# A change to a kernel

A Trainium2 kernel in raw Bass. Each change is traced through the code before it is run; then its result is given, and at the end why.

## The inputs

From the reference program:

~~~python
D_MODEL = 1024
BATCH = 1
SEQ = 256
DEPTH = 4
CHUNK = 64
N_MIXERS = 3
HEAD_DIM = 64
N_HEADS = D_MODEL // HEAD_DIM
FOX_BLOCK = 128
B_LEFT_CHUNKS = 8
REL_CLIP = 128
C_KV_HEADS = N_HEADS // 8
C_GROUP = N_HEADS // C_KV_HEADS
C_WINDOW = 128
C_LEFT_CHUNKS = C_WINDOW // CHUNK - 1
ROPE_THETA = 10000.0
D_FF = 2816
CONV_WIDTH = 3
PLE_DIM = 256
EPS = 1e-6
FORGET_BIAS = 4.0
N_A = (DEPTH + 2) // 3
N_B = (DEPTH + 1) // 3
N_C = DEPTH // 3
kernel_name = "hybrid_streaming_fox_relpos_swa_convffn"
_drawn_inputs = setup_inputs
def setup_inputs(seed: int = 0) -> dict:
    key = jax.random.key(seed)
    ks = jax.random.split(key, 24)
    f32 = jnp.float32
    D = D_MODEL
    nrm = lambda k, shape, s: jax.random.normal(k, shape, f32) * s
    gain = lambda k, shape: 1.0 + 0.05 * jax.random.normal(k, shape, f32)
    c_cols = D + 2 * C_KV_HEADS * HEAD_DIM
    return {
        "x": nrm(ks[0], (BATCH, SEQ, D), 1.0),
        "p": nrm(ks[1], (DEPTH, BATCH, SEQ, PLE_DIM), 1.0),
        "attn_norm": gain(ks[2], (DEPTH, D)),
        "w_in_a": nrm(ks[3], (N_A, D, 3 * D + N_HEADS), D ** -0.5),
        "b_f": FORGET_BIAS + 0.5 * jax.random.normal(ks[4], (N_A, N_HEADS), f32),
        "qn_a": gain(ks[5], (N_A, HEAD_DIM)),
        "kn_a": gain(ks[6], (N_A, HEAD_DIM)),
        "w_in_b": nrm(ks[7], (N_B, D, 3 * D), D ** -0.5),
        "rel_bias": nrm(ks[8], (N_B, 2 * REL_CLIP + 1, N_HEADS), 0.5),
        "qn_b": gain(ks[9], (N_B, HEAD_DIM)),
        "kn_b": gain(ks[10], (N_B, HEAD_DIM)),
        "w_in_c": nrm(ks[11], (N_C, D, c_cols), D ** -0.5),
        "sinks": nrm(ks[12], (N_C, N_HEADS), 0.5),
        "qn_c": gain(ks[13], (N_C, HEAD_DIM)),
        "kn_c": gain(ks[14], (N_C, HEAD_DIM)),
        "w_o": nrm(ks[15], (DEPTH, D, D), D ** -0.5),
        "ffn_norm": gain(ks[16], (DEPTH, D)),
        "w_up": nrm(ks[17], (DEPTH, D, 2 * D_FF), D ** -0.5),
        "conv_w": nrm(ks[18], (DEPTH, CONV_WIDTH, 2 * D_FF), CONV_WIDTH ** -0.5),
        "conv_b": nrm(ks[19], (DEPTH, 2 * D_FF), 0.01),
        "w_down": nrm(ks[20], (DEPTH, D_FF, D), D_FF ** -0.5),
        "ple_norm": gain(ks[21], (DEPTH, D)),
        "w_ple_gate": nrm(ks[22], (DEPTH, D, D), D ** -0.5),
        "w_ple_proj": nrm(ks[23], (DEPTH, PLE_DIM, D), PLE_DIM ** -0.5),
    }
def setup_inputs(seed=0):
    import zlib
    import numpy as np
    out = dict(_drawn_inputs(seed))
    spreads = {}
    factors = {'qn_a': 3.612,
     'kn_a': 4.14,
     'qn_b': 8.0,
     'kn_b': 8.0,
     'sinks': 8.0,
     'qn_c': 8.0,
     'kn_c': 8.0,
     'conv_b': 4.768,
     'ple_norm': 3.917}
    for name, (base, spread) in spreads.items():
        noise = np.random.default_rng([zlib.crc32(name.encode()), seed]).standard_normal(out[name].shape)
        drawn = base * np.exp(spread * noise) if base else spread * noise
        out[name] = __import__('jax').numpy.asarray(drawn.astype(out[name].dtype))
    for name, factor in factors.items():
        out[name] = (out[name] * factor).astype(out[name].dtype)
    return out
~~~

## The kernel

This version passes the check below. Parts that the changes do not touch are left out, as marked.

~~~python
from contextlib import ExitStack
import concourse.bass as bass
from concourse import mybir
import numpy as np
F32 = mybir.dt.float32
F32R = mybir.dt.float32r
ALU = mybir.AluOpType
ACT = mybir.ActivationFunctionType
AX = mybir.AxisListType
P = 128
D = 1024
SEQ = 256
DEPTH = 4
TT = SEQ // P
KC = D // P
HEADS = 16
HD = 64
# ... lines 18 to 26 left out
HALF = UNIT // 2
# ... lines 28 to 30 left out
ROW_UNITS = 4
DOWN_UNITS = FC // 2
DOWN_TAIL = 3
FIRST_IN, FIRST_O, FIRST_PLE, FIRST_UP, FIRST_DOWN, FIRST_GATE = [], [], [], [], [], []
# ... lines 35 to 49 left out
SEQUENCE = {m: [(0, 0), (1, 0), (0, 1), (1, 1)] + [(i, t) for i in range(2, len(b)) for t in range(TT)]
            for m, b in BLOCKS.items()}
FIRST_BLOCK = [sum(len(BLOCKS[m]) for m in MIXER[:i]) for i in range(DEPTH)]
ITEMS = {m: [s for s in SEQUENCE[m] if b[s[0]][0] != "v"] for m, b in BLOCKS.items()}
VS = {m: [s for s in SEQUENCE[m] if "v" in b[s[0]][0]] for m, b in BLOCKS.items()}
FIRST_ITEM = [sum(len(ITEMS[m]) for m in MIXER[:i]) for i in range(DEPTH)]
FIRST_V = [sum(len(VS[m]) for m in MIXER[:i]) for i in range(DEPTH)]
# ... lines 57 to 62 stand in the diff
STEP_PIECES = {FOX: {0: (8, 9), 1: (10, 11), 2: (12,), 3: (13,), 4: (14,), 5: (15,)}, SWA: {0: (3,)}}
STEP_PIECES[REL] = STEP_PIECES[FOX]
ITEMS_AFTER_PIECE = {FOX: {1: (2,), 3: (3,), 6: (4,), 7: (5,)}, SWA: {0: (2,), 1: (3,)}}
# ... lines 66 to 86 left out
class Chain:
    def __init__(self, engine, sem):
        self.engine, self.sem, self.n = engine, sem, 0
    def inc(self, ins):
        ins.then_inc(self.sem, 1)
        self.n += 1
    def wait(self):
        self.engine.wait_ge(self.sem, self.n)
def over_units(engine, first, count, body, peel=False):
# ... lines 96 to 103 left out
        for j in range(RING):
            call(j, i)
    for j in range(turns * RING, count):
# ... lines 107 to 130 stand in the diff
        p_hi = sb("p_hi", [P, 2, SEQ], F32R)
# ... lines 132 to 137 stand in the diff
        nmax = sb("nmax", [P, 2, HEADS])
        den = sb("den", [P, 2, HEADS])
        esink = sb("esink", [P, 2, HEADS])
        bf = sb("bf", [HEADS, 2])
# ... lines 142 to 158 left out
        v_hi = sb("v_hi", [P, TT, D], F32R)
        v_lo = sb("v_lo", [P, TT, D], F32R)
        pT_hi = sb("pT_hi", [P, 2, 2, 3 * P], F32R)
        pT_lo = sb("pT_lo", [P, 2, 2, 3 * P], F32R)
        qn = sb("qn", [P, 3, 512])
        with ExitStack() as only_fox:
            fz = sb("fz", [HEADS, SEQ], F32, only_fox)
            fe = sb("fe", [HEADS, SEQ], F32, only_fox)
            fmin = sb("fmin", [HEADS, SEQ], F32, only_fox)
# ... lines 168 to 180 left out
        sq = tok_row[:, 0:512]
        sc_tok = tok_row[:, 512:512 + 4 * 3 * P].rearrange("p (b n) -> p b n", b=4)
        sc_gain = gain[:, 0:2 * 3 * P].rearrange("p (b n) -> p b n", b=2)
        def sc(m, h):
            slot = h % SC[m]
            return sc_tok[:, slot, :] if slot < 4 else sc_gain[:, slot - 4, :]
        psum = ctx.enter_context(nc.psum_tensor("bank", [P, 8, 512], F32))
        bank = [psum[:, i, :] for i in range(8)]
        acc, aux = bank[:4], bank[4:]
# ... lines 190 to 197 left out
        def in_bank(i, t):
            return acc[2 * t + i] if i < 2 else acc[2 + t] if i == 3 else acc[t]
        def item_bank(m, i):
            if m == SWA and i >= 4:
                return acc[i - 4]
            return aux[i - 2] if 2 <= i < 4 else aux[2 + i % 2]
        def rstd_count(L, i):
            return FIRST_ITEM[L] + RSTD_ORDER[MIXER[L]].index(i) + 1
        def value_bank(pair):
            return aux[2 + pair % 2]
        def pt_bank(h):
            return acc[2 + h % 2]
# ... lines 210 to 212 left out
        o_banks = [acc[0], acc[1], aux[0], aux[1]]
        ple_banks = [aux[2], aux[3], acc[2], acc[3]]
        def row_bank(n, t, b):
            return (o_banks if n % 3 == 1 else acc)[2 * t + b]
        raw_landed = [sem(f"raw_landed{i}") for i in range(RAW)]
# ... lines 218 to 228 stand in the diff
        p_landed = sem("p_landed")
        rel_landed = [sem("rel_landed0"), sem("rel_landed1")]
        stored = [sem("stored0"), sem("stored1")]
        sink_ready = sem("sink_ready")
        wf_hi_ready = sem("wf_hi_ready")
        wf_zero = sem("wf_zero")
        wf_ready = sem("wf_ready")
        zero_ready = sem("zero_ready")
# ... lines 237 to 242 stand in the diff
        hT_ready = sem("hT_ready")
        half_done = sem("half_done")
        tile_done = sem("tile_done")
        in_done = sem("in_done")
        sq_ready = sem("sq_ready")
        hsum_ready = sem("hsum_ready")
        hrstd_ready = sem("hrstd_ready")
        raw_ready = sem("raw_ready")
# ... lines 251 to 256 left out
        v_hi_ready = sem("v_hi_ready")
# ... lines 258 to 260 left out
        f_done = sem("f_done")
        f_z = sem("f_z")
# ... lines 263 to 297 left out
        dve_own = sem("dve_own")
# ... lines 299 to 316 left out
        def item_cols(m, n):
            return item_heads(m, ITEMS[m][n][0]) * HD
# ... lines 319 to 324 left out
        block = ctx.enter_context(nc.Block())
        @block.sync
# ... lines 327 to 337 stand in the diff
            with sp.Fori(1, turns) as i:
                for j in range(RAW):
                    sp.wait_ge(lo_ready, i * RAW + (j - RAW + 1))
                    sp.dma_start(w_raw[:, j, :], weights[i * RAW + j]).then_inc(raw_landed[j], 16)
            for g in range(turns * RAW, 2 * UNITS):
                sp.wait_ge(lo_ready, g - RAW + 1)
                sp.dma_start(w_raw[:, g % RAW, :], weights[g]).then_inc(raw_landed[g % RAW], 16)
            for t in range(TT):
                for b in range(2):
                    c = slice(b * 512, (b + 1) * 512)
                    sp.wait_ge(x_ready, 4 * (3 * DEPTH - 1) + 2 * t + b + 1)
                    sp.dma_start(out[t * P:(t + 1) * P, c], x[:, t, c]).then_inc(stored[t], 16)
            for t in range(TT):
                sp.wait_ge(stored[t], 32)
        @block.scalar
        def _(act):
            own = Chain(act, act_own)
            def split_hi(u, slot, half, first=False, halves=(0, 1)):
                for q in halves:
                    raw, loads = half(q)
                    act.wait_ge(raw_landed[raw], loads * 16)
                    if not first and q == halves[0]:
                        act.wait_ge(unit_used, u - (RING - 1))
                    nc.scalar.activation(w_hi[:, slot, q * HALF:(q + 1) * HALF], w_raw[:, raw, :], ACT.Copy).then_inc(hi_ready, 1)
# ... lines 362 to 371 left out
            def square(n, t):
                for b in range(2):
                    c = slice(b * 512, (b + 1) * 512)
                    if n:
                        act.wait_ge(x_ready, 4 * (n - 1) + 2 * t + b + 1)
                    else:
                        act.wait_ge(x_landed[2 * t + b], 16)
                    ins = nc.scalar.activation(tok[:, t, c], x[:, t, c], ACT.Square, scale=D ** -0.5,
                                               accum_out=ssq[:, t, b:b + 1])
                ins.then_inc(ssq_ready, 1)
            def round_hT(n, t, parts=(0, 1)):
# ... lines 383 to 389 stand in the diff
                                                       ACT.Copy, scale=gain0[:, k:k + 1])
                        ins.then_inc(hT_hi_ready, 1)
                        continue
                    nc.scalar.activation(hT_hi[:, 4 * b:4 * b + 4, t * P:(t + 1) * P],
                                         row_bank(n, t, b)[:, :].rearrange("p (c s) -> p c s", c=4),
                                         ACT.Copy).then_inc(hT_hi_ready, 1)
            def sigmoids(L, t):
                for b in range(2):
                    wait_tile(act, 3 * L + 2, t, b)
                    nc.scalar.activation(tok[:, t, b * 512:(b + 1) * 512], acc[2 * t + b][:, :],
                                         ACT.Sigmoid).then_inc(sg_ready, 1)
            def norm(n, units, before=None, between=None):
# ... lines 402 to 412 left out
                round_hT(n, 0)
# ... lines 414 to 418 left out
                if between:
                    split_next(units[-1])
                    between()
                    round_hT(n, 1)
# ... lines 423 to 438 stand in the diff
                m = MIXER[L]
                item0, v0 = FIRST_ITEM[L], FIRST_V[L]
                def copy_items(*items):
                    for i in items:
# ... lines 443 to 446 left out
                        nc.scalar.activation(hi[:, c:c + k, t * P:(t + 1) * P],
                                             item_bank(m, i)[:, 0:k * P].rearrange("p (c s) -> p c s", c=k),
                                             ACT.Copy, scale=1.0 if m == SWA else item_gain(L, i)).then_inc(qkT_hi_ready, 1)
                def evacuate_item(i):
                    blk, t = ITEMS[m][i]
                    n, cols = item0 + i, item_cols(m, i)
                    src = in_bank(blk, t)
# ... lines 454 to 463 stand in the diff
                                v_hi[:, t, 0:256].rearrange("p (h c d) -> p h c d", c=2, d=HD)[:, :, twice, :],
                                src[:, P:2 * P].rearrange("p (h d) -> p h d", d=HD), ACT.Copy)
                        ins.then_inc(v_hi_ready, 1)
                def evacuate_v(j):
# ... lines 468 to 474 stand in the diff
                    own.wait()
                    own.inc(nc.scalar.activation(fe[:], fe[:], ACT.Exp, scale=-1.0))
                    own.wait()
                    nc.scalar.activation(fe[:], fe[:], ACT.Ln, bias=1.0).then_inc(f_ln, 1)
                def round_cum():
                    act.wait_ge(cum_sum, L // 3 + 1)
                    act.wait_ge(cum_zero, 1)
                    nc.scalar.activation(cum[HD:HD + HEADS, :], fz[:], ACT.Copy)
                    nc.scalar.activation(cum[0:HEADS, :], fz[:], ACT.Copy).then_inc(cum_hi_ready, 1)
# ... lines 484 to 553 left out
                def round_o(pair):
# ... lines 555 to 559 left out
                    for e in range(2):
                        r = slice(e * HD, (e + 1) * HD)
                        ins = nc.scalar.activation(hT_hi[r, pair, :], value_bank(pair)[r, e * SEQ:(e + 1) * SEQ], ACT.Copy)
# ... lines 563 to 650 left out
        def _(dve):
            own = Chain(dve, dve_own)
            def split_lo(u, slot, half, halves=(0, 1)):
                for q in halves:
                    dve.wait_ge(hi_ready, u * 2 + (q + 1))
                    cols = slice(q * HALF, (q + 1) * HALF)
                    nc.vector.tensor_tensor(w_lo[:, slot, cols], w_raw[:, half(q)[0], :], w_hi[:, slot, cols].bitcast(F32),
                                            ALU.subtract).then_inc(lo_ready, 1)
# ... lines 659 to 666 left out
            def add_tile(n, t):
                for b in range(2):
                    c = slice(b * 512, (b + 1) * 512)
                    wait_tile(dve, n - 1, t, b)
                    nc.vector.tensor_tensor(x[:, t, c], x[:, t, c], row_bank(n, t, b)[:, :], ALU.add).then_inc(x_ready, 1)
            def add_gated(L, t):
                for b in range(2):
                    c = slice(b * 512, (b + 1) * 512)
# ... lines 675 to 677 left out
                        dve.wait_ge(pp_second, 2 * (L + 1))
                    own.inc(nc.vector.tensor_tensor(tok[:, t, c], tok[:, t, c], pp[:, t, c], ALU.mult))
                    own.wait()
# ... lines 681 to 693 stand in the diff
                for b in parts:
                    dve.wait_ge(hT_hi_ready, 4 * n + 2 * t + b + 1)
                    if n == 0:
                        for k in range(4 * b, 4 * b + 4):
                            part = (slice(None), k, slice(t * P, (t + 1) * P))
                            ins = nc.vector.scalar_tensor_tensor(hT_lo[part], row_bank(0, t, b)[:, (k - 4 * b) * P:(k - 4 * b + 1) * P],
                                                                 gain0[:, k:k + 1], hT_hi[part].bitcast(F32), ALU.mult, ALU.subtract)
                        ins.then_inc(hT_ready, 1)
                        continue
                    part = (slice(None), slice(4 * b, 4 * b + 4), slice(t * P, (t + 1) * P))
                    nc.vector.tensor_tensor(hT_lo[part], row_bank(n, t, b)[:, :].rearrange("p (c s) -> p c s", c=4),
                                            hT_hi[part].bitcast(F32), ALU.subtract).then_inc(hT_ready, 1)
            def norm(n, units, add, between=None):
# ... lines 707 to 717 left out
                else:
# ... lines 719 to 721 left out
                    rest_hT(n, 0)
                    split_next(units[-2])
                    add(1)
                if between:
                    split_next(units[-1])
                    normalise(n, 1)
                    between()
                    rest_hT(n, 1)
                else:
# ... lines 731 to 751 stand in the diff
                m = MIXER[L]
                item0, v0 = FIRST_ITEM[L], FIRST_V[L]
                def sum_item(i):
                    n, cols = item0 + i, item_cols(m, i)
                    dve.wait_ge(sq_ready, n + 1)
# ... lines 757 to 760 left out
                    nc.vector.reduce_sum(hsum[:, n % 4, 0:cols // HD],
                                         sq[:, 0:cols].rearrange("p (h d) -> p h d", d=HD),
                                         axis=AX.X).then_inc(hsum_ready, 1)
                def turn_item(i):
                    n, cols = item0 + i, item_cols(m, i)
                    blk, t = ITEMS[m][i]
                    heads = cols // HD
                    which = 0 if BLOCKS[m][blk][0] == "q" else 1
                    dve.wait_ge(raw_ready, n + 1)
                    if which:
                        item = qn[:, n % 3, 0:cols].rearrange("p (h d) -> p h d", d=HD)
                        dve.wait_ge(hrstd_ready, rstd_count(L, i))
                        nc.vector.tensor_tensor(item, item, hrstd[:, n % 2, 0:heads].unsqueeze(2).to_broadcast([P, heads, HD]),
                                                ALU.mult).then_inc(qn_scaled, 1)
# ... lines 775 to 779 left out
                    halves = lambda a: a.rearrange("p (h a d) -> p h a d", a=2, d=HD // 2)
                    src, dst, table = halves(qn[:, n % 3, 0:cols]), halves(rope_s[:, i % 2, 0:cols]), rtab[:, which, 1, t, :]
                    for a in range(2):
                        ins = nc.vector.tensor_tensor(dst[:, :, a, :], src[:, :, 1 - a, :],
                                                      table[:, (1 - a) * HD // 2:(2 - a) * HD // 2].unsqueeze(1)
                                                      .to_broadcast([P, heads, HD // 2]), ALU.mult)
                    if i < 4:
                        ins.then_inc(rope_s_ready, 1)
# ... lines 788 to 792 left out
                    own.wait()
                    nc.vector.tensor_tensor(qn[:, n % 3, 0:cols], rope_c[:, 0:cols], rope_s[:, i % 2, 0:cols],
                                            ALU.add).then_inc(qn_ready, 1)
                def rest_items(*items):
                    for i in items:
# ... lines 798 to 802 left out
                        src = item_bank(m, i)[:, 0:k * P].rearrange("p (c s) -> p c s", c=k)
                        if m == SWA:
                            ins = nc.vector.tensor_tensor(lo[part], src, hi[part].bitcast(F32), ALU.subtract)
                        else:
                            ins = nc.vector.scalar_tensor_tensor(lo[part], src, item_gain(L, i), hi[part].bitcast(F32),
                                                                 ALU.mult, ALU.subtract)
                        ins.then_inc(qkT_ready, 1)
                def rest_v(j):
                    blk, t = VS[m][j]
                    kind, c, _ = BLOCKS[m][blk]
                    src = in_bank(blk, t)
# ... lines 814 to 820 stand in the diff
                            ins = nc.vector.tensor_tensor(at(v_lo), src[:, P:2 * P].rearrange("p (h d) -> p h d", d=HD),
                                                          at(v_hi).bitcast(F32), ALU.subtract)
# ... lines 823 to 828 stand in the diff
                    nc.vector.tensor_tensor(fz[:], aux[1][0:HEADS, 0:SEQ], fmin[:], ALU.add).then_inc(f_z, 1)
                def gate_sum():
                    k = L // 3
                    own.inc(nc.vector.tensor_scalar(fmin[:], fz[:], 0.0, None, ALU.min))
                    own.wait()
                    dve.wait_ge(f_ln, k + 1)
                    nc.vector.tensor_tensor_scan(fz[:], fmin[:], fe[:], 0.0, ALU.add, ALU.subtract).then_inc(cum_sum, 1)
                def rest_cum():
                    dve.wait_ge(cum_hi_ready, L // 3 + 1)
                    for r in (HD + CUM_LO, CUM_LO):
                        ins = nc.vector.tensor_tensor(cum[r:r + HEADS, :], fz[:], cum[0:HEADS, :].bitcast(F32), ALU.subtract)
                    ins.then_inc(cum_ready, 1)
# ... lines 841 to 930 left out
                def rest_o(pair):
                    dve.wait_ge(o_hi_ready, PAIRS * L + pair + 1)
                    for e in range(2):
                        r = slice(e * HD, (e + 1) * HD)
                        ins = nc.vector.tensor_tensor(hT_lo[r, pair, :], value_bank(pair)[r, e * SEQ:(e + 1) * SEQ],
# ... lines 936 to 1003 left out
                def up_unit(u, slot, half, k):
# ... lines 1005 to 1009 left out
                    nc.vector.tensor_tensor(both_c[:], up_banks(L, slot)[:, :, 0:SEQ], cross_c[:], ALU.add).then_inc(up_sum, 1)
# ... lines 1011 to 1013 left out
                    for tap in (1, 0):
                        lag = 2 - tap
                        for side, buf in ((0, gate_c), (1, up_c)):
                            if tap == 0:
                                dve.wait_ge(conv_tap, k * 2 + (2 * FC * L + side + 1))
                            ins = nc.vector.scalar_tensor_tensor(
                                buf[:, b, lag:SEQ], both_c[:, side, 0:SEQ - lag],
                                c[:, 4 * side + tap:4 * side + tap + 1], buf[:, b, lag:SEQ], ALU.mult, ALU.add)
                            if tap == 1:
                                ins.then_inc(conv_tap, 1)
                    ins.then_inc(conv_done, 1)
# ... lines 1025 to 1034 left out
                    add_gated(L, 0)
                    add_gated(L, 1)
        @block.gpsimd
# ... lines 1038 to 1044 stand in the diff
            def rsqrt(dst, src, width, done):
                own.inc(nc.gpsimd.tensor_scalar(src, src, EPS, None, ALU.add))
                own.wait()
                nc.gpsimd.tensor_tensor(dst, src, neghalf[:, 0:width], ALU.pow).then_inc(done, 1)
            def norm_rstd(n):
                for t in range(TT):
                    pool.wait_ge(ssq_ready, 2 * n + t + 1)
                    own.inc(nc.gpsimd.tensor_tensor(ssq[:, t, 0:1], ssq[:, t, 0:1], ssq[:, t, 1:2], ALU.add))
                    own.wait()
                    rsqrt(rstd[:, t:t + 1], ssq[:, t, 0:1], 1, rstd_ready)
# ... lines 1055 to 1060 stand in the diff
            pool.dma_start(bf[:], bf_in).then_inc(small_landed, 16)
            nc.gpsimd.memset(wf[:, :, :, HEADS:2 * HEADS].bitcast(F32), 0.0).then_inc(wf_zero, 1)
            nc.gpsimd.memset(cum[:].bitcast(F32), 0.0).then_inc(cum_zero, 1)
            pool.dma_start(small[:], bass.AP(smalls.tensor, 0, [[0, P], [1, S_END]])).then_inc(small_landed, 16)
            pool.wait_ge(small_landed, 48)
            for L in range(DEPTH):
                if MIXER[L] != SWA:
                    nc.gpsimd.tensor_scalar(gainT[:, L, 0:1], gainT[:, L, 0:1], HD ** -0.5 if MIXER[L] == REL else -(HD ** -0.5),
                                            None, ALU.mult).then_inc(gainT_ready, 1)
            own.inc(nc.gpsimd.tensor_scalar(hgain[:, :, 0, :], hgain[:, :, 0, :], HD ** -0.5, None, ALU.mult))
            own.wait()
            for L in range(DEPTH):
                m = MIXER[L]
                item0 = FIRST_ITEM[L]
                if L:
                    pool.wait_ge(unit_used, FIRST_GATE[L - 1])
                    pool.dma_start(p_raw(L), p_in[L]).then_inc(p_landed, 16)
# ... lines 1078 to 1084 left out
                if m == SWA:
# ... lines 1086 to 1092 left out
                    own.wait()
                def item_rstd(i):
                    n, heads = item0 + i, item_heads(m, ITEMS[m][i][0])
                    blk, t = ITEMS[m][i]
# ... lines 1097 to 1107 left out
                def turn_item(i):
                    n, heads = item0 + i, item_heads(m, ITEMS[m][i][0])
                    blk, t = ITEMS[m][i]
                    which = 0 if BLOCKS[m][blk][0] == "q" else 1
                    cols = heads * HD
# ... lines 1113 to 1143 left out
                else:
                    for i in range(len(ITEMS[m])):
                        if i == 1 and L == 0:
                            pool.dma_start(consts[:], consts_in).then_inc(consts_landed, 16)
                        if i == 4 and L == 0:
                            pool.dma_start(conv_sb[:], conv).then_inc(conv_landed, 16)
# ... lines 1150 to 1171 left out
                def up_unit(u, slot, half, k):
                    b = slot % 2
                    pool.wait_ge(silu_done, k + (FC * L + 1))
                    nc.gpsimd.tensor_tensor(gate_c[:, b, :], gate_c[:, b, :], up_c[:, b, :], ALU.mult).then_inc(prod_done, 1)
                    pool.wait_ge(gT_hi_ready, k + (FC * L + 1))
                    nc.gpsimd.tensor_tensor(gT_lo[:, k, :], gate_c[:, b, :], gT_hi[:, k, :].bitcast(F32), ALU.subtract).then_inc(gT_ready, 1)
# ... lines 1178 to 1182 left out
        def _(pe):
            def three(out_ap, l_hi, l_lo, r_hi, r_lo, start, stop):
                nc.tensor.matmul(out_ap, l_hi, r_hi, start=start, stop=False, skip_group_check=True)
                nc.tensor.matmul(out_ap, l_hi, r_lo, start=False, stop=False, skip_group_check=True)
# ... lines 1187 to 1197 stand in the diff
                ts = slice(t * P, (t + 1) * P)
                for j in chunks:
                    c = 2 * k + j
                    for l, ws in ((left_hi, (w_hi, w_lo)), (left_lo, (w_hi,))):
                        for w in ws:
                            for b in range(2):
                                col = j * D + b * 512
                                last = nc.tensor.matmul(
# ... lines 1206 to 1209 left out
            def last_rows_unit(first, k, count, t, left_hi, left_lo, banks):
                slot = (first + k) % RING
                ts = slice(t * P, (t + 1) * P)
                for b in range(2):
                    for j in range(2):
                        c = 2 * k + j
                        for l, w in ((left_hi, w_hi), (left_hi, w_lo), (left_lo, w_hi)):
                            col = j * D + b * 512
                            last = nc.tensor.matmul(banks[2 * t + b][:, :], l[:, c, ts], w[:, slot, col:col + 512], start=False,
                                                    stop=(j == 1 and l is left_lo), skip_group_check=True)
                    if b == 0:
                        last.then_inc(half_done, 1)
                return last
            def wait_unit(u):
                pe.wait_ge(lo_ready, u * 2 + 2)
            def second_pass(first, ks, count, left_hi, left_lo, next_norm):
                for k in ks:
                    if k == ks[-1] and next_norm is not None:
# ... lines 1228 to 1234 stand in the diff
                item0 = FIRST_ITEM[L]
                n0 = 3 * L
                def in_unit(i, g, u, t):
                    kind, _, units = BLOCKS[m][i]
                    width = 256 if kind == "kv" else 512
                    chunks = KC // units
                    ts = slice(t * P, (t + 1) * P)
                    for c in range(chunks):
# ... lines 1243 to 1248 left out
                        last = three(in_bank(i, t)[:, 0:width], hT_hi[:, k, ts], hT_lo[:, k, ts],
                                     w_hi[:, u % RING, col], w_lo[:, u % RING, col], k == 0, k == KC - 1)
                    return last
                def transpose_items(*items):
                    for i in items:
                        n = item0 + i
                        pe.wait_ge(qn_ready, n + 1)
                        if m == SWA and i >= 4:
                            pe.wait_ge(sq_ready, n + 1)
                        elif i >= 4:
                            pe.wait_ge(qkT_ready, item0 + (i - 3 if i < 6 else i - 1))
                        elif m == FOX and i == 3:
                            pe.wait_ge(f_z, L // 3 + 1)
# ... lines 1262 to 1268 stand in the diff
                    for j, (i, g) in enumerate(pair_units):
                        u = FIRST_IN[L] + j
                        if t == 0:
                            if j == (len(pair_units) - 1 if L else 2):
                                transpose_tok(n0, 1)
                        last = in_unit(i, g, u, t)
                        ends = g == BLOCKS[m][i][2] - 1
                        if t == 0 and ends:
                            last.then_inc(in_done, 1)
                        if t == 1:
                            last.then_inc(unit_used, 1)
# ... lines 1280 to 1285 stand in the diff
                        for part in (hT_hi, hT_lo):
                            last = nc.tensor.matmul(aux[1][0:3 * HEADS, 0:SEQ], wf[:, k3, k, :], part[:, k, :],
                                                    start=k == 0 and part is hT_hi, stop=k == KC - 1 and part is hT_lo,
                                                    skip_group_check=True)
                    last.then_inc(f_done, 1)
                transpose_items(1)
                todo = pieces(m)
                def piece(j):
                    i, g, t = todo[j]
                    u = FIRST_IN[L] + len(pair_units) + j // 2
                    if g == 0:
                        if m == SWA:
                            pe.wait_ge(sq_ready, item0 + t + 1)
                            pe.wait_ge(v_ready, FIRST_V[L] + 1)
                        elif i < 4:
                            pe.wait_ge(sq_ready, item0 + (0 if i == 2 else 2) + t + 1)
                        elif i == 4:
                            pe.wait_ge(sq_ready, item0 + 4 + t + 1)
                        else:
                            pe.wait_ge(v_ready, FIRST_V[L] + t + 1)
                    last = in_unit(i, g, u, t)
                    if t == 1:
                        last.then_inc(unit_used, 1)
                    elif g == BLOCKS[m][i][2] - 1:
                        last.then_inc(in_done, 1)
# ... lines 1311 to 1316 left out
                def score_pair(pair):
# ... lines 1318 to 1325 left out
                    halves = [slice(0, HD), slice(HD, P)]
                    for qb in range(2):
                        keys = P if qb == 0 else SEQ
                        cols = slice(qb * SEQ, qb * SEQ + keys)
                        ts = slice(qb * P, (qb + 1) * P)
                        for left, right in ((qT_hi, kT_hi), (qT_hi, kT_lo), (qT_lo, kT_hi)):
                            for e, r in enumerate(halves):
                                last = nc.tensor.matmul(aux[e][:, cols], left[r, pair, ts], right[r, kp, 0:keys],
                                                        start=left is qT_hi and right is kT_hi,
                                                        stop=m != FOX and left is qT_lo, skip_group_check=True)
                                if qb == 1 and m != FOX and left is qT_lo:
                                    last.then_inc(s_done, 1)
                        if m == FOX:
                            for e, r in enumerate(halves):
                                h = 2 * pair + e
                                last = nc.tensor.matmul(aux[e][:, cols], sel[r, h:h + 1].to_broadcast([HD, P]), cum[r, 0:keys],
                                                        start=False, stop=True, skip_group_check=True)
                                if qb == 1:
                                    last.then_inc(s_done, 1)
                def transpose_p(h):
                    g = HEADS * L + h
                    pe.wait_ge(pn_ready, 2 * g + 2)
                    if h == 0:
                        pe.wait_ge(sq_ready, item0 + (4 if m == SWA else 8))
                        pe.wait_ge(v_ready, FIRST_V[L] + (2 if m == SWA else 0))
# ... lines 1351 to 1357 stand in the diff
                    if pair in (0, 4):
                        pe.wait_ge(v_ready, FIRST_V[L] + (2 if m == SWA or pair == 0 else 4))
# ... lines 1360 to 1365 left out
                    for kc, ps, dst in ((0, slice(0, SEQ), both), (1, slice(SEQ, 3 * P), both[:, :, P:SEQ])):
                        last = three(dst, v_hi[:, kc, vc:vc + P], v_lo[:, kc, vc:vc + P],
                                     pT_hi[:, pair % 2, :, ps], pT_lo[:, pair % 2, :, ps], kc == 0, kc == TT - 1)
                    last.then_inc(pv_done, 1)
                def o_piece(k, t):
                    wait_unit(FIRST_O[L] + k)
                    if k == 0 and t == 0:
                        if m == SWA:
                            pe.wait_ge(sq_ready, item0 + 6)
# ... lines 1375 to 1380 left out
                    last = rows(FIRST_O[L], k, ROW_UNITS, t, hT_hi, hT_lo, o_banks)
                    if t == 1:
                        last.then_inc(unit_used, 1)
                    elif k == ROW_UNITS - 1:
                        last.then_inc(tile_done, 1)
# ... lines 1386 to 1414 left out
                def up_unit(u, slot, half, k):
# ... lines 1416 to 1419 left out
                    for sides in ((0,), (1,)) if first_unit else ((0, 1),):
                        for c in range(KC):
# ... lines 1422 to 1427 left out
                            for side in sides:
                                last = nc.tensor.matmul(up_banks(L, slot)[:, side, 0:SEQ], w_lo[:, *at(side)], hT_hi[:, c, :],
# ... lines 1430 to 1435 left out
                for k in range(head):
                    wait_unit(FIRST_DOWN[L] + k)
                    pe.wait_ge(gT_ready, FC * L + 2 * k + 2)
                    for t in range(TT):
                        last = rows_unit(FIRST_DOWN[L], k, DOWN_UNITS, t, gT_hi, gT_lo, acc)
                    last.then_inc(unit_used, 1)
                for k in tail:
# ... lines 1443 to 1445 left out
                    last = rows(FIRST_DOWN[L], k, DOWN_UNITS, 0, gT_hi, gT_lo, acc)
# ... lines 1447 to 1449 left out
                for k in range(ROW_UNITS):
# ... lines 1451 to 1454 left out
                    last = rows(FIRST_GATE[L], k, ROW_UNITS, 0, hT_hi, hT_lo, acc)
# ... lines 1456 to 1490 left out
def kernel(**inputs):
# ... lines 1492 to 1495 left out
    for L, m in enumerate(MIXER):
        w_in = a["w_in_" + "abc"[m]][L // 3]
        w_in = w_in[:, :3 * D] if m == FOX else w_in
# ... lines 1499 to 1501 left out
    heads = [np.stack([a[f"qn_{'abc'[m]}"][L // 3], a[f"kn_{'abc'[m]}"][L // 3]]) for L, m in enumerate(MIXER)]
    taps = np.concatenate([a["conv_w"], a["conv_b"][:, None]], 1)
    taps = taps.reshape(DEPTH, 4, 2, FC, P).transpose(4, 0, 3, 2, 1).reshape(P, DEPTH, FC, 8)
# ... lines 1505 to 1521 stand in the diff
    arrays = {k: np.ascontiguousarray(val) for k, val in arrays.items()}
    args = {k: nc.dram_tensor(k, val.shape, F32, kind="ExternalInput").ap() for k, val in arrays.items()}
    out = nc.dram_tensor("out", (SEQ, D), F32, kind="ExternalOutput").ap()
    trunk(nc, out=out, **args)
    r = run_bass_kernel_spmd(nc, [arrays], core_ids=[0])
    return r.results[0]["out"].reshape(1, SEQ, D)
~~~

## The check

Each version is built for the chip and then run in the instruction-level simulator with its race detector on. The run must end, and the outputs must be finite and agree with the reference within bounds. A version can fail by a data race, a semaphore race, a deadlock, NaN or inf, wrong values, a read of memory that it has not written, or a refusal by the build. The simulator fills memory that was never written with NaN and refuses most reads of bytes that still belong to an earlier tile.

## Change 1, to the kernel above

~~~diff
--- before.py
+++ after.py
@@ -57,6 +57,7 @@
 C_MASKF, C_MASKW, C_MASKB, C_SEL, C_COS, C_SIN, C_END = np.cumsum([0, SEQ, SEQ, 64, HEADS, 64, 128]).tolist()
 S_GAIN, S_SINK, S_END = np.cumsum([0, DEPTH * 2 * HD, HEADS]).tolist()
 CUM_LO = 32
+X_AT = KC + P + 8
 PAIRS = HEADS // 2
 LAG = {FOX: 1, REL: 1, SWA: 2}
 EARLY_PIECES = {FOX: 8, REL: 8, SWA: 3}
@@ -107,24 +108,24 @@
         call(j, None)
 def half_of(u):
     return lambda q: ((2 * u + q) % RAW, (2 * u + q) // RAW + 1)
-def trunk(nc, weights, x_in, p_in, gains, gain0_in, smalls, gainT_in, bf_in, conv, wf_in, rel_in, ident_in, consts_in, out):
+def trunk(nc, weights, first_ins, p_in, gains, smalls, gainT_in, bf_in, conv, wf_in, rel_in, consts_in, out):
     with ExitStack() as ctx:
         sb = lambda name, shape, dt=F32, c=ctx: c.enter_context(nc.sbuf_tensor(name, shape, dt))
         sem = lambda name: ctx.enter_context(nc.semaphore(name))
         w_raw = sb("w_raw", [P, RAW, HALF])
         w_hi = sb("w_hi", [P, RING, UNIT], F32R)
         w_lo = sb("w_lo", [P, RING, UNIT], F32R)
-        x = sb("x", [P, TT, D])
+        first_in = sb("first_in", [P, X_AT + TT * D])
+        gain0, ident = first_in[:, 0:KC], first_in[:, KC:KC + P]
+        x = first_in[:, X_AT:X_AT + TT * D].rearrange("p (t d) -> p t d", t=TT)
         tok = sb("tok", [P, TT, D])
         hT = sb("hT", [P, KC, 2, SEQ], F32R)
         hT_hi, hT_lo = hT[:, :, 0, :], hT[:, :, 1, :]
         gain = sb("gain", [P, D])
-        ident = sb("ident", [P, P])
         consts = sb("consts", [P, C_END])
         small = sb("small", [P, S_END])
         nsink = sb("nsink", [P, HEADS])
         gainT = sb("gainT", [P, DEPTH, 2])
-        gain0 = sb("gain0", [P, KC])
         conv_sb = sb("conv_sb", [P, DEPTH, FC, 8])
         wf = sb("wf", [P, 2, KC, 3 * HEADS], F32R)
         wf_hi, wf_lo = wf[:, :, :, 0:HEADS], wf[:, :, :, 2 * HEADS:3 * HEADS]
@@ -132,6 +133,7 @@
         p_lo = sb("p_lo", [P, 2, SEQ], F32R)
         ssq = sb("ssq", [P, TT, 2])
         rstd = sb("rstd", [P, TT])
+        rstd_sq = sb("rstd_sq", [P, TT])
         hsum = sb("hsum", [P, 4, 8])
         hrstd = sb("hrstd", [P, 2, 8])
         neghalf = sb("neghalf", [P, 8])
@@ -218,11 +220,9 @@
         hi_ready = sem("hi_ready")
         lo_ready = sem("lo_ready")
         unit_used = sem("unit_used")
-        ident_landed = sem("ident_landed")
         consts_landed = sem("consts_landed")
         small_landed = sem("small_landed")
         x_landed = [sem(f"x_landed{i}") for i in range(4)]
-        gain0_landed = sem("gain0_landed")
         gain_landed = sem("gain_landed")
         wf_landed = sem("wf_landed")
         conv_landed = sem("conv_landed")
@@ -237,6 +237,7 @@
         x_ready = sem("x_ready")
         ssq_ready = sem("ssq_ready")
         rstd_ready = sem("rstd_ready")
+        rstd_sq_ready = sem("rstd_sq_ready")
         tok_ready = sem("tok_ready")
         tr_done = sem("tr_done")
         hT_hi_ready = sem("hT_hi_ready")
@@ -327,11 +328,8 @@
         def _(sp):
             for t in range(TT):
                 for b in range(2):
-                    c = slice(b * 512, (b + 1) * 512)
-                    sp.dma_start(x[:, t, c], x_in[t * P:(t + 1) * P, c]).then_inc(x_landed[2 * t + b], 16)
-                if t == 0:
-                    sp.dma_start(ident[:], ident_in).then_inc(ident_landed, 16)
-                    sp.dma_start(gain0[:], gain0_in).then_inc(gain0_landed, 16)
+                    c = slice(X_AT * (t or b) + t * D + b * 512, X_AT + t * D + (b + 1) * 512)
+                    sp.dma_start(first_in[:, c], first_ins[:, c]).then_inc(x_landed[2 * t + b], 16)
                 for g in range(t * 2, t * 2 + 2):
                     sp.dma_start(w_raw[:, g, :], weights[g]).then_inc(raw_landed[g], 16)
             turns = 2 * UNITS // RAW
@@ -383,7 +381,6 @@
                 for b in parts:
                     act.wait_ge(tr_done, 4 * n + 2 * t + b + 1)
                     if n == 0:
-                        act.wait_ge(gain0_landed, 16)
                         for k in range(4 * b, 4 * b + 4):
                             ins = nc.scalar.activation(hT_hi[:, k, t * P:(t + 1) * P],
                                                        row_bank(0, t, b)[:, (k - 4 * b) * P:(k - 4 * b + 1) * P],
@@ -423,16 +420,16 @@
                 else:
                     split_next(units[-1])
                     round_hT(n, 1)
+            for b in range(2):
+                round_hT(0, 0, parts=(b,))
+                split_hi(0, 0, half_of(0), first=True, halves=(b,))
+            split_hi(1, 1, half_of(1), first=True, halves=(0,))
             square(0, 0)
-            for b in range(2):
-                split_hi(0, 0, half_of(0), first=True, halves=(b,))
-                round_hT(0, 0, parts=(b,))
-            split_hi(1, 1, half_of(1), first=True)
+            split_hi(1, 1, half_of(1), first=True, halves=(1,))
+            split_hi(2, 2, half_of(2), first=True)
             square(0, 1)
-            split_hi(2, 2, half_of(2), first=True)
-            split_hi(3, 3, half_of(3), first=True, halves=(0,))
             round_hT(0, 1)
-            split_hi(3, 3, half_of(3), first=True, halves=(1,))
+            split_hi(3, 3, half_of(3), first=True)
             act.wait_ge(wf_landed, 16)
             nc.scalar.activation(wf_hi, wf_raw[:], ACT.Copy).then_inc(wf_hi_ready, 1)
             for L in range(DEPTH):
@@ -454,10 +451,14 @@
                     wait_block(act, L, blk, t)
                     if n >= 3:
                         act.wait_ge(qk_tr, n - 2)
-                    nc.scalar.activation(qn[:, n % 3, 0:cols], src[:, 0:cols], ACT.Copy).then_inc(raw_ready, 1)
+                    if L == 0:
+                        act.wait_ge(rstd_sq_ready, t + 1)
+                    nc.scalar.activation(qn[:, n % 3, 0:cols], src[:, 0:cols], ACT.Copy,
+                                         scale=1.0 if L else rstd[:, t:t + 1]).then_inc(raw_ready, 1)
                     if n:
                         act.wait_ge(hsum_ready, n)
-                    nc.scalar.activation(sq[:, 0:cols], src[:, 0:cols], ACT.Square, scale=HD ** -0.5).then_inc(sq_ready, 1)
+                    nc.scalar.activation(sq[:, 0:cols], src[:, 0:cols], ACT.Square,
+                                         scale=HD ** -0.5 if L else rstd_sq[:, t:t + 1]).then_inc(sq_ready, 1)
                     if BLOCKS[m][blk][0] == "kv":
                         for twice in range(2):
                             ins = nc.scalar.activation(
@@ -468,7 +469,8 @@
                     blk, t = VS[m][j]
                     c = BLOCKS[m][blk][1]
                     wait_block(act, L, blk, t)
-                    nc.scalar.activation(v_hi[:, t, c * 512:(c + 1) * 512], in_bank(blk, t)[:, :], ACT.Copy).then_inc(v_hi_ready, 1)
+                    nc.scalar.activation(v_hi[:, t, c * 512:(c + 1) * 512], in_bank(blk, t)[:, :], ACT.Copy,
+                                         scale=1.0 if L else rstd[:, t:t + 1]).then_inc(v_hi_ready, 1)
                 def gate_logs():
                     act.wait_ge(f_z, L // 3 + 1)
                     own.inc(nc.scalar.activation(fe[:], fz[:], ACT.Abs))
@@ -681,13 +683,9 @@
                     nc.vector.tensor_tensor(x[:, t, c], x[:, t, c], tok[:, t, c], ALU.add).then_inc(x_ready, 1)
             def normalise(n, t):
                 dve.wait_ge(rstd_ready, 2 * n + t + 1)
-                if n:
-                    dve.wait_ge(gain_landed, 16 * n)
+                dve.wait_ge(gain_landed, 16 * n)
                 for b in range(2):
                     c = slice(b * 512, (b + 1) * 512)
-                    if n == 0:
-                        nc.vector.tensor_scalar(tok[:, t, c], x[:, t, c], rstd[:, t:t + 1], None, ALU.mult).then_inc(tok_ready, 1)
-                        continue
                     nc.vector.scalar_tensor_tensor(tok[:, t, c], x[:, t, c], rstd[:, t:t + 1], gain[:, c],
                                                    ALU.mult, ALU.mult).then_inc(tok_ready, 1)
             def rest_hT(n, t, parts=(0, 1)):
@@ -731,21 +729,13 @@
                     normalise(n, 1)
                     split_next(units[-1])
                     rest_hT(n, 1)
-            dve.wait_ge(x_landed[0], 16)
-            dve.wait_ge(x_landed[1], 16)
-            normalise(0, 0)
-            dve.wait_ge(gain0_landed, 16)
             for b in range(2):
+                rest_hT(0, 0, parts=(b,))
                 split_lo(0, 0, half_of(0), halves=(b,))
-                rest_hT(0, 0, parts=(b,))
             split_lo(1, 1, half_of(1))
-            dve.wait_ge(x_landed[2], 16)
-            dve.wait_ge(x_landed[3], 16)
-            normalise(0, 1)
             split_lo(2, 2, half_of(2))
-            split_lo(3, 3, half_of(3), halves=(0,))
             rest_hT(0, 1)
-            split_lo(3, 3, half_of(3), halves=(1,))
+            split_lo(3, 3, half_of(3))
             dve.wait_ge(wf_hi_ready, 1)
             nc.vector.tensor_tensor(wf_lo, wf_raw[:], wf_hi.bitcast(F32), ALU.subtract).then_inc(wf_ready, 1)
             for L in range(DEPTH):
@@ -814,7 +804,11 @@
                     dve.wait_ge(v_hi_ready, v0 + j + 1)
                     if kind == "v":
                         cols = slice(c * 512, (c + 1) * 512)
-                        ins = nc.vector.tensor_tensor(v_lo[:, t, cols], src[:, :], v_hi[:, t, cols].bitcast(F32), ALU.subtract)
+                        if L == 0:
+                            ins = nc.vector.scalar_tensor_tensor(v_lo[:, t, cols], src[:, :], rstd[:, t:t + 1],
+                                                                 v_hi[:, t, cols].bitcast(F32), ALU.mult, ALU.subtract)
+                        else:
+                            ins = nc.vector.tensor_tensor(v_lo[:, t, cols], src[:, :], v_hi[:, t, cols].bitcast(F32), ALU.subtract)
                     else:
                         for twice in range(2):
                             at = lambda a: a[:, t, 0:256].rearrange("p (h c d) -> p h c d", c=2, d=HD)[:, :, twice, :]
@@ -823,6 +817,17 @@
                     ins.then_inc(v_ready, 1)
                 def gate_in():
                     k = L // 3
+                    if L == 0:
+                        dve.wait_ge(f_done, 1)
+                        own.inc(nc.vector.tensor_copy(fe[:], aux[1][0:HEADS, SEQ:2 * SEQ]))
+                        own.inc(nc.vector.tensor_scalar(fmin[:], aux[1][2 * HEADS:3 * HEADS, 0:SEQ], 0.0, None, ALU.add))
+                        own.wait()
+                        own.inc(nc.vector.tensor_tensor(fz[:], aux[1][0:HEADS, 0:SEQ], fmin[:], ALU.add))
+                        own.wait()
+                        own.inc(nc.vector.tensor_tensor(fmin[:], fz[:], fe[:], ALU.mult))
+                        own.wait()
+                        nc.vector.tensor_scalar(fz[:], fmin[:], bf[:, 0:1], None, ALU.add).then_inc(f_z, 1)
+                        return
                     dve.wait_ge(f_done, k + 1)
                     own.inc(nc.vector.tensor_scalar(fmin[:], aux[1][2 * HEADS:3 * HEADS, 0:SEQ], bf[:, k:k + 1], None, ALU.add))
                     own.wait()
@@ -1038,7 +1043,8 @@
         def _(pool):
             own = Chain(pool, pool_own)
             def load_gain(n):
-                pool.wait_ge(tok_ready, 4 * n)
+                if n > 1:
+                    pool.wait_ge(tok_ready, 4 * (n - 1))
                 pool.dma_start(gain[:], bass.AP(gains.tensor, n * D, [[0, P], [1, D]])).then_inc(gain_landed, 16)
             def load_bias(pair):
                 pool.dma_start(rel[:, pair % 2, :, :], rel_in[:, 2 * pair:2 * pair + 2, :]).then_inc(rel_landed[pair % 2], 16)
@@ -1055,6 +1061,9 @@
             own.inc(nc.gpsimd.memset(neghalf[:], -0.5))
             own.wait()
             norm_rstd(0)
+            for t in range(TT):
+                pool.wait_ge(rstd_ready, t + 1)
+                nc.gpsimd.tensor_scalar(rstd_sq[:, t:t + 1], rstd[:, t:t + 1], HD ** -0.5, 1.0, ALU.mult, ALU.mult).then_inc(rstd_sq_ready, 1)
             pool.dma_start(p_raw(0), p_in[0]).then_inc(p_landed, 16)
             pool.dma_start(wf_raw[:], wf_in).then_inc(wf_landed, 16)
             pool.dma_start(gainT[:], gainT_in).then_inc(small_landed, 16)
@@ -1187,11 +1196,14 @@
                 return nc.tensor.matmul(out_ap, l_lo, r_hi, start=False, stop=stop, skip_group_check=True)
             def transpose_tok(n, t):
                 for b in range(2):
-                    pe.wait_ge(tok_ready, 4 * n + 2 * t + b + 1)
+                    if n:
+                        pe.wait_ge(tok_ready, 4 * (n - 1) + 2 * t + b + 1)
+                    else:
+                        pe.wait_ge(x_landed[2 * t + b], 16)
                     for c in range(4):
                         k = 4 * b + c
                         last = nc.tensor.transpose(row_bank(n, t, b)[:, c * P:(c + 1) * P],
-                                                   tok[:, t, k * P:(k + 1) * P], ident[:])
+                                                   (tok if n else x)[:, t, k * P:(k + 1) * P], ident)
                     last.then_inc(tr_done, 1)
             def rows_unit(first, k, count, t, left_hi, left_lo, banks, chunks=(0, 1)):
                 slot = (first + k) % RING
@@ -1228,7 +1240,6 @@
                         transpose_tok(next_norm, 0)
                     rows = last_rows_unit if k == ks[-1] else rows_unit
                     rows(first, k, count, 1, left_hi, left_lo, acc).then_inc(unit_used, 1)
-            pe.wait_ge(ident_landed, 16)
             transpose_tok(0, 0)
             for L in range(DEPTH):
                 m = MIXER[L]
@@ -1262,7 +1273,7 @@
                         elif n and i < 2:
                             pe.wait_ge(qkT_ready, item0)
                         for c in range(item_place(m, i)[3]):
-                            last = nc.tensor.transpose(item_bank(m, i)[:, c * P:(c + 1) * P], qn[:, n % 3, c * P:(c + 1) * P], ident[:])
+                            last = nc.tensor.transpose(item_bank(m, i)[:, c * P:(c + 1) * P], qn[:, n % 3, c * P:(c + 1) * P], ident)
                         last.then_inc(qk_tr, 1)
                 pair_units = [(i, g) for i in range(2) for g in range(BLOCKS[m][i][2])]
                 for t in range(TT):
@@ -1280,6 +1291,11 @@
                 transpose_items(0)
                 if m == FOX:
                     k3 = L // 3
+                    if L == 0:
+                        pe.wait_ge(rstd_ready, TT)
+                        for t in range(TT):
+                            nc.tensor.transpose(aux[1][0:HEADS, SEQ + t * P:SEQ + (t + 1) * P],
+                                                       rstd[:, t:t + 1].to_broadcast([P, HEADS]), ident)
                     pe.wait_ge(wf_zero, 1)
                     pe.wait_ge(wf_ready, 1)
                     for k in range(KC):
@@ -1351,7 +1367,7 @@
                     if h >= 2:
                         pe.wait_ge(pt_ready, g - 1)
                     for c in range(3):
-                        last = nc.tensor.transpose(pt_bank(h)[:, c * P:(c + 1) * P], sc(m, h)[:, c * P:(c + 1) * P], ident[:])
+                        last = nc.tensor.transpose(pt_bank(h)[:, c * P:(c + 1) * P], sc(m, h)[:, c * P:(c + 1) * P], ident)
                     last.then_inc(pt_done, 1)
                 def values(pair):
                     pe.wait_ge(pt_ready, HEADS * L + 2 * pair + 2)
@@ -1505,17 +1521,16 @@
     dist = np.clip(P + np.arange(P)[:, None] - np.arange(SEQ)[None, :], -P, P) + P
     arrays = {
         "weights": np.stack(units).reshape(UNITS, P, 2, HALF).transpose(0, 2, 1, 3).reshape(2 * UNITS, P, HALF),
-        "x_in": a["x"][0],
+        "first_ins": np.concatenate([a["attn_norm"][0].reshape(KC, P).T, np.eye(P, dtype=np.float32), np.zeros((P, 8), np.float32),
+                                     a["x"][0].reshape(TT, P, D).transpose(1, 0, 2).reshape(P, TT * D)], 1),
         "p_in": a["p"][:, 0].reshape(DEPTH, SEQ, 2, P).transpose(0, 3, 2, 1),
         "gains": np.stack([a[k][L] for L in range(DEPTH) for k in ("attn_norm", "ffn_norm", "ple_norm")]),
-        "gain0_in": a["attn_norm"][0].reshape(KC, P).T,
         "smalls": np.concatenate([np.stack(heads).ravel(), a["sinks"].ravel()]),
         "gainT_in": np.tile(np.stack(heads).transpose(2, 0, 1), (2, 1, 1)),
         "bf_in": a["b_f"].T,
         "conv": taps,
         "wf_in": a["w_in_a"][:, :, 3 * D:].reshape(2, KC, P, HEADS).transpose(2, 0, 1, 3),
         "rel_in": a["rel_bias"][0][dist].transpose(0, 2, 1),
-        "ident_in": np.eye(P, dtype=np.float32),
         "consts_in": constants(),
     }
     nc = bacc.Bacc("TRN2", target_bir_lowering=False, num_devices=1)
~~~

### Trace

**Step 1. The hunks in order.**
- `X_AT = KC + P + 8` = 144.
- `trunk`: `x_in`, `gain0_in` and `ident_in` merge into `first_ins`. `x`, `gain0` and `ident` become views of `first_in` [P, 2192]. `rstd_sq` is new.
- Semaphores: `ident_landed` and `gain0_landed` go, `rstd_sq_ready` comes.
- SP: four DMAs of `first_in` columns onto `x_landed[0..3]`.
- ACT: the gain wait goes, the prologue is reordered, and layer 0 evacuations take scale `rstd` or `rstd_sq`.
- DVE: norm 0's `normalise` goes, `rest_v` scales, and `gate_in` has a layer 0 branch.
- Pool: `load_gain` counts shift, `rstd_sq` is computed.
- PE: norm 0 transposes raw `x`. `rstd` is transposed into `aux[1]` columns 256..511.
- Host: builds `first_ins`.

**Step 2. Do the DMA slices cover the views?** The start is `X_AT * (t or b) + t * D + b * 512`.
- (0,0): 0..656, holding gain0, ident, pad and x columns 0..511.
- (0,1): 656..1168.
- (1,0): 144+1024 = 1168..1680.
- (1,1): 1680..2192.

There is no gap or overlap. The host concatenates 8+128+8+2048 = 2192 columns. `reshape(TT, P, D).transpose(1, 0, 2)` puts token t*128+p at partition p, as `x[:, t, c]` expects. `reshape(KC, P).T` fits `gain0[:, k:k+1]`.

**Step 3. Who waits for ident and gain0 now?** PE: `pe.wait_ge(x_landed[2 * t + b], 16)` with t=b=0 precedes the first transpose, and that DMA carries ident. Sixteen is the full count, which the Trainium skill's page "DMA: Bandwidth & Descriptors" requires. ACT reads gain0 after `tr_done` 1, and DVE after `hT_hi_ready` 1, so both are behind the same landing. DVE no longer waits on `x_landed`. Its first touch of `x` is `add_tile`, after `wait_tile` on PE work that follows all four landings. ACT's `square(0, t)` keeps its own waits.

**Step 4. Can the prologue lock up?**
- ACT: round b0, split0 q0, round b1, split0 q1, split1 q0, square(0,0), split1 q1, split2, square(0,1), round_hT(0,1), split3.
- DVE: rest b0, lo0 q0, rest b1, lo0 q1, lo1, lo2, rest_hT(0,1), lo3.
- PE: transposes t=0 from `x_landed`, then units 0 and 1, then `transpose_tok(n0, 1)` at j=2.

Split2 wants halves 4 and 5, which SP loads as `lo_ready` advances on lo0 and lo1; none of those needs t=1. Round(0,1) needs `tr_done` 3 and 4, for which PE needs only units 0 and 1 and landed x. `hi_ready` keeps its order: halves 0,1,2,3,4,5, then 6,7. Pool's `norm_rstd(0)` needs `ssq_ready` 2, from square(0,1), which waits on nothing from Pool. Then `wf_landed` follows. No cycle appears. The lines in `in_unit` that wait for hT are left out, but their counts are unchanged.

**Step 5. Do the transposes collide with accumulators?** `row_bank(0,0,b)` is acc[0], acc[1]; `row_bank(0,1,b)` is acc[2], acc[3]. Block 0 at t=0 writes acc[0], whose readers finish before `hT_ready`, as before. The t=1 transposes precede any `in_bank(i,1)` write. Moving them earlier meets no other user of acc[2] or acc[3], since unit outputs at t=0 stay in acc[0] and acc[1].

**Step 6. tok_ready counts.** Norm 1 gives 1..4, norm 2 gives 5..8, and so on. `transpose_tok` waits `4 * (n - 1) + 2 * t + b + 1`: for n=1, 1..4; for n=11, the last is 44, the total of eleven norms. `load_gain(2)` waits 4, meaning norm 1 has read `gain`; `load_gain(11)` waits 40. `load_gain(1)` waits for none, and no norm has read `gain` by then. `sc_gain` scratch shares those bytes; the old count of 4 came before any score, so it never protected them. The call's place is left out, and so are any other `tok_ready` waits.

**Step 7. tok without its normalised contents.** ACT's Square of x writes `tok[:, t, :]`, and later `sq` covers `tok[:, 0, 0:512]`. Is this pair ordered? The item waits `rstd_sq_ready, t + 1`, which Pool gives after `rstd_ready`, itself after `ssq_ready` from the Square. Score scratch over the rest comes after items of t=1, behind `rstd_sq_ready` 2.

**Step 8. rstd and its readers.** Pool waits `rstd_ready, t + 1` before reading `rstd`, so its own write is complete. ACT sees both tensors through `rstd_sq_ready`. `evacuate_v` has no wait, but the items of blocks 0 and 1 for both t come earlier in ACT's sequence. DVE's `rest_v` waits `v_hi_ready`, behind ACT. PE waits `rstd_ready, TT`. Norm 1 overwrites `rstd` after `ssq_ready` 3, which follows `x_ready` and the O projection, behind every reader.

**Step 9. Is the algebra right?** hT now holds (x·gain)ᵀ. The row scale is per token, which is the partition of q, k and v banks, so `rstd[:, t:t+1]` is the right scalar. `sq` = (src·rstd·HD^-0.5)², as before. `v_lo` = src·rstd − v_hi. The later head norms see scaled values, so EPS acts as before. ACT scale as a [P,1] operand is legal.

**Step 10. The forget gate.** Its output is heads by tokens, so rstd must run along columns. PE transposes `rstd[:, t:t+1].to_broadcast([P, HEADS])`, [128,16], into `aux[1][0:16, 256+t*128 ...]`, [16,128]. Two trips fill 256..511. Then the f matmul with `start=k == 0` clears the bank's bits. Does that lose the transposed values? The PSUM page of the Trainium skill says only bits are cleared and unwritten bytes keep their data. The f group writes columns 0..255 alone, and no later accumulating matmul hits 256.. before the read.

DVE waits `f_done, 1`, on the last matmul after the transposes in PE order. Copy to `fe`, `fmin` from the lo rows, wait, `fz` = sum, wait, `fmin` = fz·fe, wait, then `fz` = fmin + bf with `f_z`. Each dependent step has `own.wait()`, and the sum takes one PSUM input. ACT overwrites `fe` after `f_z`. PE's item 3, the next user of aux[1], waits `f_z`. The gate is bias plus scaled product, as required.

**Step 11. bf, build and space.** `bf` is read at the same call as before; its landing wait, Pool's `pool.wait_ge(small_landed, 48)`, was not among the removed lines. The `ident` edits turn handles into APs of the same shape; in left-out lines any use would still index an AP. Space grows by 32 bytes of pad and a tiny `rstd_sq`; the total cannot be formed.

**Step 12. Weighing.** No fault is found. The riskiest new access is DVE's read of the transposed rstd in aux[1], closed by `dve.wait_ge(f_done, 1)` with data surviving the start flag, and on the other side by PE's `f_z` wait. Left-out uses of `tok_ready` or the removed semaphores are the remaining risk. The forecast is that the version should pass.

Verdict before the run: it passes the check (chance of passing: 86 in 100).

### Result

The version passed the check.

## Why change 1 passed

A near version failed with a data race:

~~~text
PsumBankConflict: PSUM bank conflict (core 0): DVE READ(bank) and the earlier PE WRITE(bank) both use PSUM bank 5, partitions 0-31, and nothing orders them: the earlier instruction is PE instruction #134 and engine DVE is only synchronized with PE instructions through #118.
Prior Instruction I-7538 :  PE Matmult out=[dt.float32@bank_set+2560:[[4096, 48], [1, 256]]] in=[dt.float32r@hT_set+3840:[[4096, 128], [1, 256]], dt.float32r@wf_set+336:[[768, 128], [1, 48]]] start_tensor_calc=False stop_tensor_calc=True tile_size=(128, 64) tile_position=(0, 0)  update:S[f_done]++1
[cut]
~~~

From that version to this one:

~~~diff
--- before.py
+++ after.py
@@ -239,5 +239,4 @@
         rstd_ready = sem("rstd_ready")
         rstd_sq_ready = sem("rstd_sq_ready")
-        rows_ready = sem("rows_ready")
         tok_ready = sem("tok_ready")
         tr_done = sem("tr_done")
@@ -820,7 +819,6 @@
                     k = L // 3
                     if L == 0:
-                        dve.wait_ge(rows_ready, 1)
+                        dve.wait_ge(f_done, 1)
                         own.inc(nc.vector.tensor_copy(fe[:], aux[1][0:HEADS, SEQ:2 * SEQ]))
-                        dve.wait_ge(f_done, 1)
                         own.inc(nc.vector.tensor_scalar(fmin[:], aux[1][2 * HEADS:3 * HEADS, 0:SEQ], 0.0, None, ALU.add))
                         own.wait()
@@ -1297,7 +1295,6 @@
                         pe.wait_ge(rstd_ready, TT)
                         for t in range(TT):
-                            last = nc.tensor.transpose(aux[1][0:HEADS, SEQ + t * P:SEQ + (t + 1) * P],
+                            nc.tensor.transpose(aux[1][0:HEADS, SEQ + t * P:SEQ + (t + 1) * P],
                                                        rstd[:, t:t + 1].to_broadcast([P, HEADS]), ident)
-                        last.then_inc(rows_ready, 1)
                     pe.wait_ge(wf_zero, 1)
                     pe.wait_ge(wf_ready, 1)
~~~

The easiest place to break was DVE's first read of `aux[1]`. That bank holds the transposed `rstd` in columns 256 to 511 and also receives the gate matmuls in columns 0 to 255. The passing code puts `dve.wait_ge(f_done, 1)` before `tensor_copy(fe[:], aux[1][0:HEADS, SEQ:2 * SEQ])`, and `f_done` rises on the last gate matmul.

The near version waited for `rows_ready`, raised by the second transpose, and took `f_done` only after the copy. The message names bank 5, which is `aux[1]`, and a PE write of 48 partitions by 256 columns that updates `f_done`: PE #134. DVE was synchronized only through #118. The gap of 16 equals KC = 8 times the two parts of `hT`, so #118 is likely the last transpose and the cut DVE read likely the `fe` copy.

The rule, from the message and the Trainium skill's PSUM page alike, is that order between two engines is owed per bank and 32-partition quadrant, even for disjoint columns.

The copied values also survive the gate group: the same page says `first_mm` clears bits, not data, and later overwrites hit only columns 0 to 255. On the other side, PE's item 3, the next to write `aux[1]`, waits for `f_z`. How the near version would behave on a chip was not run; the page says such a pair collides.

The trace in hindsight. The forecast was right. Step 10 decided it: it placed the read behind `dve.wait_ge(f_done, 1)`, followed the data through the start flag and closed the reuse with `f_z`. It did not state that disjoint columns of one bank still collide, which is why that wait must cover the gate matmuls too.

Step 4 is false in "as `lo_ready` advances on lo0 and lo1": halves 4 and 5 wait for `lo_ready` 1 and 2, both from lo0. Step 5 is false in "Moving them earlier": the `j == 2` line is unchanged.

The pass settles, for the simulator, the doubts over left-out lines: the `load_gain` call, other `tok_ready` waits and space. Steps 4, 6 and 11 rested on such lines.

To carry over. When a change packs a second small result into unused columns of a PSUM bank, check that the first read by another engine waits for the last PE write to that bank and quadrant that is not itself ordered behind that read, not merely for the write of the columns it reads.
